# A change to a kernel

A Trainium2 kernel in raw Bass. Each change is traced through the code before it is run; then its result is given, and at the end why.

## The inputs

From the reference program:

~~~python
D_MODEL = 1024
BATCH = 1
SEQ = 512
DEPTH = 2
CTX_LEN = 256
GRID_W = 64
CHUNK = 64
CONV_W = 3
EPS = 1e-6
M_INIT = -1e30
N_MOD = 6
N_EVEN = (DEPTH + 1) // 2
N_ODD = DEPTH // 2
GLA_HEADS = 4
GLA_DK = D_MODEL // (2 * GLA_HEADS)
GLA_DV = D_MODEL // GLA_HEADS
GLA_QK = GLA_HEADS * GLA_DK
GLA_V = GLA_HEADS * GLA_DV
GLA_GATE_RANK = 16
GLA_GATE_TAU = 16.0
SSD_HEADDIM = 64
SSD_HEADS = D_MODEL // SSD_HEADDIM
SSD_STATE = 128
SSD_GROUPS = 2
SSD_INNER = SSD_HEADS * SSD_HEADDIM
SSD_BC = SSD_GROUPS * SSD_STATE
SSD_XBC = SSD_INNER + 2 * SSD_BC
A_SIZES = (GLA_QK, GLA_QK, GLA_V, GLA_V, 2 * GLA_GATE_RANK, SSD_INNER, SSD_XBC, 2 * SSD_HEADS)
A_SPLITS = [sum(A_SIZES[:i + 1]) for i in range(len(A_SIZES) - 1)]
A_IN = sum(A_SIZES)
A_MIX = GLA_V + SSD_INNER
MLSTM_INNER = 2 * D_MODEL
MLSTM_HEADS = 4
MLSTM_DH = MLSTM_INNER // MLSTM_HEADS
QKV_BLOCK = 4
D_FF = -(-(8 * D_MODEL) // (3 * 256)) * 256
kernel_name = 'hybrid_gla_ssd_mlstm_prefix_trunk'
~~~

The reference program's inputs, by name, type and shape:

~~~text
x: float32 [1, 512, 1024]
c: float32 [1, 1024]
ctx: float32 [1, 256, 1024]
c_ctx: float32 [1024]
w_mod: float32 [2, 1024, 6144]
b_mod: float32 [2, 6144]
norm_mix: float32 [2, 1024]
norm_ffn: float32 [2, 1024]
ffn_w1: float32 [2, 1024, 2816]
ffn_w3: float32 [2, 1024, 2816]
ffn_w2: float32 [2, 2816, 1024]
a_w_in: float32 [1, 1024, 5696]
a_gla_w_gate: float32 [1, 2, 16, 512]
a_gla_b_gate: float32 [1, 2, 512]
a_gla_norm: float32 [1, 256]
a_ssd_conv_w: float32 [1, 3, 1536]
a_ssd_conv_b: float32 [1, 1536]
a_ssd_A_log: float32 [1, 2, 16]
a_ssd_dt_bias: float32 [1, 2, 16]
a_ssd_D: float32 [1, 16]
a_ssd_norm: float32 [1, 1024]
a_w_out: float32 [1, 2048, 1024]
b_w_up: float32 [1, 1024, 4096]
b_conv_w: float32 [1, 3, 2048]
b_conv_b: float32 [1, 2048]
b_wq: float32 [1, 512, 4, 4]
b_wk: float32 [1, 512, 4, 4]
b_wv: float32 [1, 512, 4, 4]
b_w_if: float32 [1, 2, 6144, 8]
b_b_if: float32 [1, 2, 8]
b_mh_norm: float32 [1, 2048]
b_skip: float32 [1, 2048]
b_w_down: float32 [1, 2048, 1024]
final_norm: float32 [1024]
~~~

## The kernel

This version passes the check below. Parts that the changes do not touch are left out, as marked.

~~~python
from contextlib import ExitStack
import concourse.bass as bass
from concourse import mybir
F32 = mybir.dt.float32
F32R = mybir.dt.float32r
ALU = mybir.AluOpType
ACT = mybir.ActivationFunctionType
P = 128
D = 1024
KD = D // P
LAT = 512
CTX = 256
T = LAT + CTX
GRID_W = 64
GRID_H = LAT // GRID_W
# ... lines 16 to 21 left out
RING = 4
# ... lines 23 to 26 left out
SSD_HEADS = 16
ML_HEADS = 4
ML_DH = 512
Q0, K0, V0, G0, Z0, X0, B0, C0, PROJ0 = 0, 4, 8, 16, 24, 32, 40, 42, 44
COL_R = 3072
COL_Z = 3104
# ... lines 33 to 41 stand in the diff
MOD_UNITS = 12
MOD_LATE = 40
def table_rows():
    at = {}
# ... lines 46 to 48 left out
    for table, rows in ((1, t1), (2, t2)):
        n = 0
        for name, count in rows:
# ... lines 52 to 55 left out
ROWS = table_rows()
TABLE_LEN = [max(n + c for t, n, c in ROWS.values() if t == k) for k in range(3)]
def table_loads(a):
    def rows(w):
        while len(w.shape) > 1:
            w = w.rearrange("a b -> (a b)") if len(w.shape) == 2 else w.rearrange("a b c -> (a b c)")
        return w.rearrange("(r p) -> r p", p=P)
    sources = {"b_mod": a["b_mod"], "norm_mix": a["norm_mix"], "norm_ffn": a["norm_ffn"], "final_norm": a["final_norm"],
               "gla_b": a["a_gla_b_gate"], "gla_norm": a["a_gla_norm"], "conv_w": a["a_ssd_conv_w"],
               "conv_b": a["a_ssd_conv_b"], "ssd_norm": a["a_ssd_norm"], "c": a["c"], "c_ctx": a["c_ctx"],
               "m_conv_w": a["b_conv_w"], "m_conv_b": a["b_conv_b"], "mh_norm": a["b_mh_norm"], "skip": a["b_skip"]}
    return [(*ROWS[name][:2], rows(w)) for name, w in sources.items()]
def each_ring(eng, n0, count, body):
    first, last = n0 // RING, (n0 + count) // RING
    while first < min(2, last):
        for s in range(RING):
            body(first, s)
        first += 1
    if first < last:
        with eng.Fori(first, last) as r:
            for s in range(RING):
                body(r, s)
# ... lines 78 to 80 left out
    def __call__(self, ins, sem=None, wait=True):
        sem = sem or self.own
# ... lines 83 to 89 left out
    segs, n = {}, 0
    def seg(name, count, kt, w, col0=0, w_odd=None):
        nonlocal n
        assert n % RING == 0 and count % RING == 0
        n0 = n
# ... lines 95 to 100 left out
        segs[name] = (n0, count, kt, src)
# ... lines 102 to 123 left out
def trunk(nc, a, out):
    segs = weight_segments(a)
    base, end = -(-nc.sbuf_base // 32) * 32, nc.sbuf_usable_end
    with ExitStack() as stack:
        top = [base]
        def sem(name):
            return stack.enter_context(nc.semaphore(name))
        def sb(name, shape, dt=F32, offset=None):
            size = 4
            for d in shape[1:]:
                size *= d
            where = top[0] if offset is None else arena_at + offset
            if offset is None:
                top[0] += -(-size // 32) * 32
            assert where + size <= end, (name, where + size - end)
            return nc.alloc_sbuf_tensor_at(name, shape, dt, offset=where)
        def dram(name, shape):
            return nc.dram_tensor(name, shape, F32, kind="Internal").ap()
        xT_at = top[0]
        xT = sb("xT", [P, KD, T])
        act_hi_at = top[0]
        act_hi = sb("act_hi", [P, KD, T], F32R)
        act_lo_at = top[0]
        act_lo = sb("act_lo", [P, KD, T], F32R)
# ... lines 148 to 150 left out
        ident = sb("ident", [P, P])
# ... lines 152 to 158 left out
        rdiag = sb("rdiag", [P, T])
# ... lines 160 to 162 left out
        PS = stack.enter_context(nc.psum_tensor("PS", [P, 4096], F32))
        def slot(s):
            return PS[:, 1024 * s:1024 * s + T]
        def bank(b, n=512):
            return PS[:, 512 * b:512 * b + n]
# ... lines 168 to 177 left out
        proj0 = dram("proj0", (PROJ0, P, T))
# ... lines 179 to 181 left out
        mm_done = sem("mm_done")
        evac = sem("evac")
        act_ready = sem("act_ready")
        act_own, dve_own, pool_own = sem("act_own"), sem("dve_own"), sem("pool_own")
        tab_in, x_in, consts = sem("tab_in"), sem("x_in"), sem("consts")
        tab_tr, x_tr, x_put, c_silu, mod_mm, mod_put = (sem(n) for n in ("tab_tr", "x_tr", "x_put", "c_silu", "mod_mm", "mod_put"))
        tab_put = sem("tab_put")
        mod_in = [sem(f"mod_in{s}") for s in range(3)]
# ... lines 190 to 205 left out
        stage = sb("stage", [P, RING, T], offset=24576)
# ... lines 207 to 236 left out
        go2 = sb("go2", [P, 2, T], offset=64512)
# ... lines 238 to 244 stand in the diff
        y_ready, e4_done, kd_done, tr_done, tr_put, u_mm, s_done, sc_mm, a_done, o_mm, o_put, g_in, gsq_done, gfull = (
            sem("gla_" + n) for n in ("y_ready", "e4_done", "kd_done", "tr_done", "tr_put", "u_mm", "s_done", "sc_mm", "a_done",
                                      "o_mm", "o_put", "g_in", "gsq_done", "gfull"))
        wg_in, k2_done = sem("gla_wg_in"), sem("gla_k2_done")
# ... lines 249 to 291 stand in the diff
        hid_lo = sb("hid_lo", [P, 8, T], F32R, offset=36864)
# ... lines 293 to 371 left out
        SCORE_BANKS = (4, 5, 2, 3, 4, 5)
# ... lines 373 to 377 left out
        def diagonals(t, off, n, step):
            ap = t[:, off:off + P]
            return bass.AP(tensor=ap.tensor, offset=ap.offset, ap=[list(ap.ap[0]), [step, n], [1, P]])
# ... lines 381 to 384 left out
        def out_count(n, i):
            return 16 * sum(1 for m in range(MIX0, n) if MIXED[m - MIX0][0] != "x" and m % 2 == i)
# ... lines 387 to 389 left out
        READY = {name: KD * i for i, name in enumerate(("mix0", "gla", "ssd", "ffn0", "mix1", "ml0", "ml1", "ffn1"))}
# ... lines 391 to 394 left out
        def _(sp):
# ... lines 396 to 411 left out
            for name, (n0, count, kt, src) in segs.items():
                def load(r, s, kt=kt, src=src):
                    sp.wait_ge(w_split, r * RING + (s - RING + 1))
                    sp.dma_start(w_raw[:, s, 0:kt], src(r, s)).then_inc(w_in[s], 16)
                if name == "qkv":
# ... lines 417 to 424 left out
                    each_ring(sp, 2 * RING, 2 * RING, load_both)
                elif name == "mix":
                    wk = a["a_w_in"][0].rearrange("(k p) m -> p k m", p=P)
                    for i, (kind, j) in enumerate(MIXED):
                        n = n0 + i
# ... lines 430 to 435 stand in the diff
                            load(r, s)
                            if not (first and s < 2):
                                sp.wait_ge(mf_step, (r * RING + (s - LATE0 - 1)) * (2 * KD))
                            col = r * (RING * P) + (s + MOD_LATE - LATE0 - 48 * layer) * P
                            sp.dma_start(mf_ring[:, s % 2], wmods[layer][:, :, bass.ds(col, P)]).then_inc(mf_in[s % 2], 16)
# ... lines 441 to 451 left out
        def _(pool):
# ... lines 453 to 462 left out
            chain(pool.affine_select(out=tri[:, 1], in_=tri[:, 1], compare_op=ALU.is_ge, fill=0.0, base=0,
                                     pattern=[[-1, P]], channel_multiplier=1), consts)
# ... lines 465 to 473 left out
            for name, (n0, count, kt, src) in segs.items():
                if name == "mix":
                    pool.wait_ge(act_ready, READY["mix0"] + KD)
# ... lines 477 to 479 left out
                    pool.tensor_tensor(rd_lo[:], rd_raw[:], rd_hi[:].bitcast(F32), ALU.subtract).then_inc(rd_split, 1)
# ... lines 481 to 495 stand in the diff
                if name in ("mout0", "mout1"):
                    each_ring(pool, n0, RING, lambda r, s: split(r, s, kt))
                    for h in range(3) if name == "mout0" else (3,):
                        for d in range(2):
                            pool.wait_ge(de_done, DE_DONE0 + 2 * h + d + 1)
                            blocks = diagonals((Wf, Wb)[d][:].rearrange("p c t -> p (c t)"), 0, 4, LAT + P)
                            pool.affine_select(out=blocks, in_=blocks, compare_op=ALU.is_ge, fill=-1e30, base=0,
                                               pattern=[[0, 4], [1 - 2 * d, P]], channel_multiplier=2 * d - 1).then_inc(mk_done, 1)
# ... lines 504 to 516 left out
        def _(pe):
# ... lines 518 to 602 left out
            def project_unit(name, r, s, kt, hi, lo, n, ready, ready0, between=None, late=None):
                pe.wait_ge(w_split, r * RING + (s + 1))
                if not (isinstance(r, int) and r == 0):
                    pe.wait_ge(evac, r * RING + (s - RING + 1))
                    if name in WITH_MOD and not (isinstance(r, int) and r <= 1):
                        pe.wait_ge(m_put, r * RING + (s - 2 * RING + 1))
                if late == "late":
                    pe.wait_ge(mf_put, r * RING + (s - RING + 1 - LATE0))
                for k in range(kt):
                    if s == 0:
                        pe.wait_ge(ready, ready0 + k + 1)
                    last = tile_products(s, k, kt, hi, lo, n)
                    if between and k % 2 == 0:
                        between(k // 2)
                    if late and k in (4, 6):
                        late_columns(r, s, k)
                    if name in WITH_MOD and not (isinstance(r, int) and r == 0) and k % 2 == 0:
                        if k == 0:
                            pe.wait_ge(m_step, (r * RING + (s - RING + 1)) * (2 * KD))
                        m, v = k // 4, k // 2 % 2
                        pe.matmul(PS[:, mod_col(s) + k // 2:mod_col(s) + k // 2 + 1], m_acc[:, s % 2, v, m * P:m * P + P],
                                  ones[:, 0:1], start=False, stop=False, skip_group_check=True)
                last.then_inc(mm_done, 1)
# ... lines 626 to 789 left out
                out_products(k, (0, 1))
# ... lines 791 to 800 stand in the diff
            for d in range(2):
# ... lines 802 to 817 stand in the diff
                        for c in range(2):
                            last = pe.matmul(out[:, c * CTX:c * CTX + CTX], B[:, LAT + c * P:LAT + c * P + P], C[:, LAT:T],
                                             start=True, stop=True)
                    else:
                        for c in range(2):
# ... lines 823 to 885 stand in the diff
                rstd_spread(T, 2 + g, (rdiag, rdiag2)[g])
            project("out1", act_hi, act_lo, T, act_ready, READY["ssd"], together=2)
            def norm_products(name, n):
                pe.wait_ge(evac, segs[{"ffn0": "up00", "mix1": "xm", "ffn1": "up10"}.get(name, "end")][0])
# ... lines 890 to 1044 left out
        def _(act):
# ... lines 1046 to 1064 left out
            def norm(name, n, layer, which, permute=False):
# ... lines 1066 to 1070 left out
                for k in range(KD):
# ... lines 1072 to 1075 left out
                    for c0, c1, col in parts:
                        src, dst = nt[:, k % 2, c0:c1], nh[:, k % 2, c0:c1]
                        if permute and col == 0:
                            src = src.rearrange("p (r c) -> p r c", c=GRID_W)
                            dst = dst.rearrange("p (c r) -> p r c", r=GRID_H)
                        chain(act.activation(dst, src, ACT.Identity, scale=mscale[:, layer, which, k, col:col + 1],
                                             bias=modv[:, mod(layer, 3 * which, k), col:col + 1]), nh_done)
# ... lines 1083 to 1086 left out
            for u in range(4):
                act.wait_ge(mod_mm, u + 1)
                act.activation(mrow[:, 512 * u:512 * u + 512], bank(MOD_BANKS[u])[0:2], ACT.Copy).then_inc(mrow_put, 1)
            act.wait_ge(mod_put, 1)
            norm("mix0", T, 0, 0)
            win = a["a_w_in"][0].rearrange("(k p) m -> p k m", p=P)
# ... lines 1093 to 1098 stand in the diff
                    act.wait_ge(st_out[s], r * 16)
                act.activation(stage[:, s], slot(s), func).then_inc(evac, 1)
                act.wait_ge(evac, r * RING + (s + 1))
                act.dma_start(proj0[bass.ds(r * RING + (s + tile0), 1)].rearrange("a p t -> p (a t)"), stage[:, s]).then_inc(st_out[s], 16)
            each_ring(act, segs["qkv"][0], 16, lambda r, s: to_stage(r, s, ACT.Copy, 0))
# ... lines 1104 to 1135 left out
            def output_copy(h, i):
                c = CHUNKS[0][i]
                act.wait_ge(o_mm, 6 * h + i + 1)
                act.activation(oT[:, :, c * P:c * P + P], bank(6 + i % 2, 2 * P).rearrange("p (v t) -> p v t", v=2),
                               ACT.Copy).then_inc(o_put, 1)
            def evacuate(n):
                kind, j = MIXED[n - MIX0]
                act.wait_ge(mm_done, n + 1)
                if n - 2 >= MIX0:
                    before, i = MIXED[n - 2 - MIX0]
                    if before == "x":
# ... lines 1147 to 1153 stand in the diff
            def conv_silu(j):
                act.wait_ge(conv_step, 5 * (j + 1))
                act.activation(stage[:, 2 + j % 2], stage[:, 2 + j % 2], ACT.Silu).then_inc(silu_done, 1)
                act.wait_ge(silu_done, j + 1)
                act.dma_start(proj0[X0 + j], stage[:, 2 + j % 2]).then_inc(b_out[2 + j % 2], 16)
# ... lines 1159 to 1161 left out
            for h in range(GLA_HEADS):
                first = MIX0 + 1 + 7 * h
# ... lines 1164 to 1194 left out
                for t in range(2):
                    i, n = (first + t) % 2, first + t
                    act.wait_ge(b_out[i], out_count(n + 1, i))
                    act.dma_start(ga[:, t], proj0[G0 + 2 * h + t]).then_inc(g_in, 16)
                if h + 1 < GLA_HEADS:
                    load_head(h + 1)
# ... lines 1201 to 1207 stand in the diff
                    act.wait_ge(go_out, 16 * 6)
                    for k in range(4):
# ... lines 1210 to 1215 stand in the diff
                act.wait_ge(o_put, 6 * h + 6)
# ... lines 1217 to 1220 left out
                evacuate(first + 5)
# ... lines 1222 to 1234 left out
                else:
                    for k in range(3, 6):
                        src = go4[:, k] if k < 4 else go2[:, k - 4]
                        act.activation(act_hi[:, k], src, ACT.Copy).then_inc(nhi_done, 1)
                    for t in range(2):
                        act.wait_ge(gfull, 2 * h + t + 1)
                        act.activation(act_hi[:, 2 * h + t], oT[:, t], ACT.Copy).then_inc(nhi_done, 1)
                    conv_silu(3 * h + 1)
# ... lines 1243 to 1267 stand in the diff
                act.wait_ge(r_nbd, d + 1)
                end = T - 1 if d == 0 else LAT
                chain(act.activation(r_al[:, d], r_nb[:, d, LAT:T], ACT.Exp, bias=Grow[:, d, end:end + 1]), r_ald)
# ... lines 1271 to 1341 stand in the diff
                root(T, 4 * P, 2 + g, g)
            for g in range(2):
                for t in range(4 * g, 4 * g + 4):
                    act.wait_ge(yn_done, t + 1)
                    act.activation(act_hi[:, t], yT[:, t], ACT.Copy).then_inc(nhi_done, 1)
            def hidden(layer, n):
                for g in range(3):
                    n0, count = segs[f"up{layer}{g}"][:2]
# ... lines 1350 to 1524 left out
        def _(dve):
# ... lines 1526 to 1809 left out
            residual("out0", 0, 2, T, tiles=(0, 1))
            chain(dve.scalar_tensor_tensor(r_p[:], r_p[:], 1.0, r_e[:], ALU.add, ALU.mult))
            chain(dve.scalar_tensor_tensor(r_zz[:], r_p[:], 2.0, r_zz[:], ALU.mult, ALU.add))
            chain(dve.tensor_scalar(r_ab[:], r_zz[:], 1e-19, None, ALU.max), r_dt)
            dve.wait_ge(r_ez, 2)
            chain(dve.tensor_scalar(r_zz[:], r_zz[:], rowc[:, 2:3], -1.0, ALU.mult, ALU.mult))
            for d in range(2):
                for c0, c1 in ((0, LAT), (LAT, T)):
                    src, dst = r_zz[:, c0:c1], Grow[:, d, c0:c1]
# ... lines 1819 to 1854 stand in the diff
                    dve.wait_ge(s_mm, p - 1)
                for d in range(2):
                    w = al[:, d, :, 16 * d + 2 * p:16 * d + 2 * p + 2].unsqueeze(3).broadcast_to([P, 2, 2, 64])
                    dve.tensor_tensor(xal[:, p % 2, :, d].rearrange("p c (h f) -> p c h f", h=2),
                                      xtok[:, p % 2, 4:6].rearrange("p c (h f) -> p c h f", h=2), w, ALU.mult).then_inc(xal_done, 1)
# ... lines 1860 to 1891 stand in the diff
            for g in range(2):
                rstd_diagonal(T, g, (rdiag, rdiag2)[g])
# ... lines 1894 to 1903 left out
            def ffn(layer, n):
                for g in range(3):
                    n0, count = segs[f"up{layer}{g}"][:2]
# ... lines 1907 to 2134 left out
~~~

## The check

Each version is built for the chip and then run in the instruction-level simulator with its race detector on. The run must end, and the outputs must be finite and agree with the reference within bounds. A version can fail by a data race, a semaphore race, a deadlock, NaN or inf, wrong values, a read of memory that it has not written, or a refusal by the build. The simulator fills memory that was never written with NaN and refuses most reads of bytes that still belong to an earlier tile. The race detector takes semaphore waits and drains, with what follows from them, as order. Queue order serves between TensorE's matmuls and transposes, except in the row-tile case below; on another engine it does not order a compute instruction's write after an earlier compute instruction's read, whatever the distance. It also counts as data races, when nothing orders them, two engines on one PSUM bank and 32-partition quadrant, reads included; two matmuls from different row tiles of one tiling mode into one bank and quadrant; and two Pool instructions in which different Q7 cores both read or both write the same 16 partitions, the cores being counted from each operand's start partition. A wait on an engine's compute instruction covers its earlier compute instructions. Most reads of SBUF or PSUM bytes last written under another tensor's name are refused, padding included.

## Change 1, to the kernel above

~~~diff
--- before.py
+++ after.py
@@ -33,9 +33,10 @@
 COL_DT = 5664
 MIXED = [("z", 0)]
 for _h in range(GLA_HEADS):
-    MIXED += [("g", 2 * _h), ("g", 2 * _h + 1), ("z", 2 * _h + 1), ("x", 3 * _h), ("x", 3 * _h + 1), ("x", 3 * _h + 2)]
+    MIXED += [("g", 2 * _h), ("g", 2 * _h + 1), ("x", 3 * _h), ("z", 2 * _h + 1), ("x", 3 * _h + 1)]
     if _h < 3:
         MIXED += [("z", 2 * _h + 2)]
+    MIXED += [("x", 3 * _h + 2)]
 MIX0 = 16
 PROJ_TILE = {"g": G0, "z": Z0, "x": X0}
 PROJ_COL = {"g": 16 * P, "z": COL_Z, "x": COL_Z + 8 * P}
@@ -238,7 +239,7 @@
         xT_d, go_d = dram("xT_d", (KD, P, T)), dram("go_d", (6, P, T))
         x_sp, x_rl, go_out, go_in = sem("x_sp"), sem("x_rl"), sem("gla_go_out"), sem("gla_go_in")
         b_out = [sem(f"b_out{i}") for i in range(4)]
-        g_silu, z_silu = sem("gla_g_silu"), sem("ssd_z_silu")
+        g_silu = sem("gla_g_silu")
         hq_in, wg_zero, gate_mm, abs_done, min_done, ln_done, g_ready, x_ready, e0_done, qd_done, e1_done, e3_done = (
             sem("gla_" + n) for n in ("hq_in", "wg_zero", "gate_mm", "abs_done", "min_done", "ln_done", "g_ready", "x_ready",
                                       "e0_done", "qd_done", "e1_done", "e3_done"))
@@ -249,43 +250,52 @@
         CHUNKS = ((4, 5, 0, 1, 2, 3), (5, 4, 3, 2, 1, 0))
         KD_ORDER = [(d, CHUNKS[d][i]) for i in range(5) for d in range(2)]
         PAIRS = SSD_HEADS // 2
-        DL, DC, DB = 0, 4 * LAT, 4 * LAT + 2 * CTX
-        Dm = sb("Dm", [P, 2, DB + 6 * P], offset=0)
-        cb = sb("cb", [P, DB], offset=26624)
-        Grow = sb("Grow", [32, 2, T], offset=36864)
-        xt = sb("xt", [P, 2, T], offset=43008)
-        xtok = sb("xtok", [P, 2, 6, P], offset=49152)
-        sz = sb("sz", [P, 2, T], offset=55296)
-        bct = sb("bct", [P, 2, T], offset=61440)
-        Btok = sb("Btok", [P, 2, P], offset=67584)
-        nb = sb("nb", [P, 2, 6, 32], offset=68608)
-        al = sb("al", [P, 2, 2, 32], offset=70144)
-        ssS = sb("ssS", [P, 2, 2, P], offset=70656)
-        xal = sb("xal", [P, 2, 2, 2, P], offset=72704)
-        dcol = sb("dcol", [P, PAIRS], offset=76800)
-        rowc = sb("rowc", [32, 4], offset=76832)
-        Cb = [nc.alloc_sbuf_tensor_at("Cb0", [P, 2, LAT], F32, offset=act_hi_at + 2 * DB * 4),
-              sb("Cb1", [P, 2, LAT], offset=76864)]
-        Mm = nc.alloc_sbuf_tensor_at("Mm", [P, 2, DB], F32, offset=act_hi_at)
+        DL, DC, DM = 0, 4 * LAT, 4 * LAT + 2 * CTX
+        cb = nc.alloc_sbuf_tensor_at("cb", [P, DM], F32, offset=act_hi_at)
+        Dm = [sb(f"Dm{i}", [P, DM], offset=4 * DM * i) for i in range(3)]
+        Dm.append(nc.alloc_sbuf_tensor_at("Dm3", [P, DM], F32, offset=act_hi_at + 4 * DM))
+        xal = nc.alloc_sbuf_tensor_at("xal", [P, 2, 2, 2, P], F32, offset=act_hi_at + 8 * DM)
+        Db = sb("Db", [P, 2, T], offset=30720)
+        rows = sb("rows", [P, 2, 2, T], offset=36864)
+        Cb = sb("Cb", [P, 2, 2, LAT], offset=49152)
+        xt = sb("xt", [P, 2, T], offset=57344)
+        xtok = sb("xtok", [P, 2, 6, P], offset=63488)
+        bct = sb("bct", [P, 2, T], offset=69632)
+        Btok = sb("Btok", [P, 2, P], offset=75776)
+        nb = sb("nb", [P, 2, 6, 32], offset=76800)
+        al = sb("al", [P, 2, 2, 32], offset=78336)
+        ssS = sb("ssS", [P, 2, 2, P], offset=78848)
+        dcol = sb("dcol", [P, PAIRS], offset=81952)
+        rowc = sb("rowc", [32, 4], offset=81984)
+        g_d = dram("g_d", (2, SSD_HEADS, T))
         rdiag2 = sb("rdiag2", [P, T], offset=12288)
         snacc = [sb("snacc0", [P, T], offset=0), sb("snacc1", [P, T], offset=3072)]
         ssq = sb("ssq", [P, 2, T], offset=6144)
         yT = nc.alloc_sbuf_tensor_at("yT", [P, KD, T], F32, offset=act_lo_at)
+        Grow = sb("Grow", [32, 2, T], offset=24576)
         r_ab = sb("r_ab", [32, T], offset=0)
         r_e = sb("r_e", [32, T], offset=3072)
         r_s2 = sb("r_s2", [32, T], offset=6144)
         r_p = sb("r_p", [32, T], offset=9216)
         r_zz = sb("r_zz", [32, T], offset=12288)
         r_ln = sb("r_ln", [32, T], offset=18432)
-        r_nb = sb("r_nb", [32, 2, T], offset=43008)
-        r_al = sb("r_al", [32, 2, CTX], offset=49152)
-        row_in, r_ez, r_dt, r_lnd, r_nbd, r_ald, ct_mm, ct_put, bc_in, cb_mm, cb_put, xt_in, xt_tr, xt_put, xal_done, s_mm = (
+        r_nb = sb("r_nb", [32, 2, T], offset=49152)
+        r_al = sb("r_al", [32, 2, CTX], offset=55296)
+        row_in, r_ez, r_dt, r_lnd, r_nbd, r_ald, ct_mm, ct_put, bc_in, cb_mm, cb_put, xt_tr, xt_put, xal_done, s_mm = (
             sem("ssd_" + n) for n in ("row_in", "r_ez", "r_dt", "r_lnd", "r_nbd", "r_ald", "ct_mm", "ct_put", "bc_in", "cb_mm",
-                                      "cb_put", "xt_in", "xt_tr", "xt_put", "xal_done", "s_mm"))
-        ss_put, rows_mm, exp_done, mask_done, m_done, cbeta_done, y_mm, y_put, y_done, ysq_done, ysum = (
-            sem("ssd_" + n) for n in ("ss_put", "rows_mm", "exp_done", "mask_done", "m_done", "cbeta_done", "y_mm", "y_put", "y_done",
+                                      "cb_put", "xt_tr", "xt_put", "xal_done", "s_mm"))
+        r_grow = sem("ssd_r_grow")
+        xt_in = [sem(f"ssd_xt_in{i}") for i in range(2)]
+        g_out, G_OUT0 = x_in, 32
+        z_back, Z_BACK0 = tab_in, 16 * len(table_loads(a))
+        b1_in, B1_IN0 = mod_in[0], 32
+        rows_in, ROWS_IN0 = mod_in[1:3], 16
+        cb_exp, CB_EXP0 = x_tr, 12
+        cb_read, CB_READ0 = x_put, 12
+        ss_put, exp_done, mask_done, m_done, cbeta_done, y_mm, y_put, y_done, ysq_done, ysum = (
+            sem("ssd_" + n) for n in ("ss_put", "exp_done", "mask_done", "m_done", "cbeta_done", "y_mm", "y_put", "y_done",
                                       "ysq_done", "ysum"))
-        yn_done, e_done, rows_read = sem("ssd_yn_done"), sem("ssd_e_done"), sem("ssd_rows_read")
+        yn_done = sem("ssd_yn_done")
         fsg = sb("fsg", [P, 2, T], offset=0)
         fhp = sb("fhp", [P, 2, T], offset=6144)
         hid_hi = sb("hid_hi", [P, 8, T], F32R, offset=12288)
@@ -430,6 +440,37 @@
                         col = PROJ_COL[kind] + j * P
                         sp.wait_ge(w_split, n - RING + 1)
                         sp.dma_start(w_raw[:, n % RING], wk[:, :, col:col + P]).then_inc(w_in[n % RING], 16)
+                elif name == "out1":
+                    sp.wait_ge(r_grow, 4)
+                    for d in range(2):
+                        sp.dma_start(g_d[d], Grow[16 * d:16 * d + 16, d, :]).then_inc(g_out, 16)
+                    for i in range(4):
+                        sp.wait_ge(b_out[i], out_count(segs["out0"][0], i) if i < 2 else 96)
+                    for k, tile in enumerate((B0, C0)):
+                        sp.dma_start(bct[:, k], proj0[tile]).then_inc(bc_in, 16)
+                    for p in range(2):
+                        sp.dma_start(xt[:, p], proj0[X0 + p]).then_inc(xt_in[p], 16)
+                    sp.wait_ge(g_out, G_OUT0 + 32)
+                    def load_rows(h):
+                        src = bass.AP(tensor=g_d.tensor, offset=g_d.offset + h * T, ap=[[0, P], [SSD_HEADS * T, 2], [1, T]])
+                        sp.dma_start(rows[:, h % 2], src).then_inc(rows_in[h % 2], 16)
+                    load_rows(0)
+                    load_rows(1)
+                    sp.dma_start(rdiag[:], proj0[C0 + 1]).then_inc(b1_in, 16)
+                    each_ring(sp, n0, RING, load)
+                    sp.wait_ge(mm_done, n0)
+                    for p in range(PAIRS):
+                        sp.dma_start(yT[:, p], proj0[Z0 + p]).then_inc(z_back, 16)
+                    sp.wait_ge(cb_mm, 6)
+                    sp.dma_start(bct[:, 0], proj0[B0 + 1]).then_inc(b1_in, 16)
+                    for h in range(2, SSD_HEADS):
+                        sp.wait_ge(exp_done, 2 * h - 2)
+                        load_rows(h)
+                        if h % 2 and h > 3:
+                            p = h // 2
+                            sp.wait_ge(y_done, p - 1)
+                            sp.dma_start(xt[:, p % 2], proj0[X0 + p]).then_inc(xt_in[p % 2], 16)
+                    each_ring(sp, n0 + RING, count - RING, load)
                 elif name in ("up00", "down00", "up01", "down01", "up02"):
                     def with_mod(layer, first=False):
                         def body(r, s):
@@ -481,15 +522,14 @@
                 if name == "out1":
                     each_ring(pool, n0, RING, lambda r, s: split(r, s, kt))
                     for h in range(SSD_HEADS):
-                        d = Dm[:, h % 2]
-                        pool.wait_ge(e_done, 2 * h + 1)
+                        pool.wait_ge(exp_done, 2 * h + 1)
                         for off, n, step in ((DL, 4, LAT + P), (DC, 2, CTX + P)):
-                            blocks = diagonals(d, off, n, step)
-                            pool.affine_select(out=blocks, in_=blocks, compare_op=ALU.is_ge, fill=-1e30, base=0,
+                            blocks = diagonals(Dm[h % 4], off, n, step)
+                            pool.affine_select(out=blocks, in_=blocks, compare_op=ALU.is_ge, fill=0.0, base=0,
                                                pattern=[[0, n], [1, P]], channel_multiplier=-1).then_inc(mask_done, 1)
-                        pool.wait_ge(e_done, 2 * h + 2)
-                        blocks = diagonals(d, DB, 6, P)
-                        pool.affine_select(out=blocks, in_=blocks, compare_op=ALU.is_ge, fill=-1e30, base=0,
+                        pool.wait_ge(exp_done, 2 * h + 2)
+                        blocks = diagonals(Db[:, h % 2], 0, 6, P)
+                        pool.affine_select(out=blocks, in_=blocks, compare_op=ALU.is_ge, fill=0.0, base=0,
                                            pattern=[[0, 6], [-1, P]], channel_multiplier=1).then_inc(mask_done, 1)
                     each_ring(pool, n0 + RING, count - RING, lambda r, s: split(r, s, kt))
                     continue
@@ -791,10 +831,11 @@
             pe.wait_ge(gfull, 8)
             for s in (2, 3):
                 project_unit("out0", n0 // RING, s, KD, act_hi, act_lo, T, act_ready, READY["gla"])
-            each_ring(pe, n0 + RING, RING, lambda r, s: project_unit("out0", r, s, KD, act_hi, act_lo, T, act_ready, READY["gla"]))
-            pe.wait_ge(evac, segs["out1"][0])
+            for s in (0, 1):
+                project_unit("out0", n0 // RING + 1, s, KD, act_hi, act_lo, T, act_ready, READY["gla"])
             pe.wait_ge(r_nbd, 2)
             pe.wait_ge(r_ald, 2)
+            pe.wait_ge(evac, n0 + 4)
             for d in range(2):
                 for c in range(6):
                     pe.transpose(bank(6)[:, (6 * d + c) * 32:(6 * d + c) * 32 + 32], r_nb[:, d, c * P:c * P + P], ident[0:32, 0:32])
@@ -802,16 +843,20 @@
                 for c in range(2):
                     last = pe.transpose(bank(7)[:, (2 * d + c) * 32:(2 * d + c) * 32 + 32], r_al[:, d, c * P:c * P + P], ident[0:32, 0:32])
             last.then_inc(ct_mm, 1)
+            project_unit("out0", n0 // RING + 1, 2, KD, act_hi, act_lo, T, act_ready, READY["gla"])
+            pe.wait_ge(ct_put, 2)
+            project_unit("out0", n0 // RING + 1, 3, KD, act_hi, act_lo, T, act_ready, READY["gla"])
             def group_products(g):
-                pe.wait_ge(bc_in, 32 * (g + 1))
-                pe.wait_ge(ct_put, 2)
                 if g:
-                    pe.wait_ge(xt_put, 4 * g)
-                    pe.wait_ge(ss_put, 4 * g)
+                    pe.wait_ge(b1_in, B1_IN0 + 32)
+                    pe.wait_ge(ss_put, 4)
+                else:
+                    pe.wait_ge(bc_in, 32)
+                    pe.wait_ge(evac, segs["out1"][0] - 1)
                 for i in range(6):
                     if 6 * g + i >= 2:
                         pe.wait_ge(cb_put, 6 * g + i - 1)
-                    B, C, out = bct[:, 0], bct[:, 1], bank(6 + i % 2)
+                    B, C, out = bct[:, 0], rdiag if g else bct[:, 1], bank(4 + i % 2)
                     if i < 4:
                         last = pe.matmul(out[:], B[:, i * P:i * P + P], C[:, 0:LAT], start=True, stop=True)
                     elif i == 4:
@@ -823,63 +868,56 @@
                             last = pe.transpose(out[:, c * P:c * P + P], B[:, LAT + c * P:LAT + c * P + P], ident[:])
                     last.then_inc(cb_mm, 1)
             def x_transposes(p):
-                pe.wait_ge(xt_in, 32 * (p + 1))
-                if p % 4 == 0:
-                    pe.wait_ge(cb_put, 6 * (p // 4 + 1))
+                pe.wait_ge(xt_in[p % 2], 16 * (p // 2 + 1))
                 if p:
-                    pe.wait_ge(ss_put, p)
+                    pe.wait_ge(xt_put, p)
+                else:
+                    pe.wait_ge(evac, segs["out1"][0])
                 for c in range(6):
                     last = pe.transpose(slot(3)[:, c * P:c * P + P], xt[:, p % 2, c * P:c * P + P], ident[:])
                 last.then_inc(xt_tr, 1)
             def states(p):
                 pe.wait_ge(xal_done, 2 * p + 2)
-                pe.wait_ge(xt_put, p + 1)
+                pe.wait_ge(cb_put, 6 * (p // 4 + 1))
+                if p:
+                    pe.wait_ge(ss_put, p)
                 for c in range(2):
-                    last = pe.matmul(bank(6)[:, 0:2 * P], Btok[:, c], xal[:, p % 2, c].rearrange("t d f -> t (d f)"),
+                    last = pe.matmul(bank(5)[:, 0:2 * P], Btok[:, c], xal[:, p % 2, c].rearrange("t d f -> t (d f)"),
                                      start=c == 0, stop=c == 1)
                 last.then_inc(s_mm, 1)
-            def rows(h):
-                for d in range(2):
-                    if h:
-                        pe.wait_ge(rows_read, 2 * h - 1 + d)
-                    for c0, c1 in ((0, 512), (512, 768)):
-                        r = 16 * d + h
-                        last = pe.matmul(slot(d)[:, c0:c1], ident[0:32, r:r + 1].broadcast_to([32, P]), Grow[:, d, c0:c1],
-                                         start=True, stop=True)
-                    last.then_inc(rows_mm, 1)
-            def head_products(h):
-                p, f = h // 2, h % 2 * 64
-                pe.wait_ge(m_done, h + 1)
-                pe.wait_ge(cbeta_done, h + 1)
-                pe.wait_ge(xt_put, p + 1)
+            def pair_products(p):
+                y = slot(p % 2)
+                pe.wait_ge(cbeta_done, 2 * p + 2)
                 pe.wait_ge(ss_put, p + 1)
-                if p and h % 2 == 0:
-                    pe.wait_ge(y_put, p)
-                y, d = slot(2)[f:f + 64], Mm[:, h % 2]
+                if p >= 2:
+                    pe.wait_ge(y_put, p - 1)
+                for k in range(2):
+                    for f in range(2):
+                        last = pe.matmul(y[64 * f:64 * f + 64, 0:LAT], ssS[:, p % 2, k, 64 * f:64 * f + 64], Cb[:, f, k],
+                                         start=k == 0, stop=False)
+                last.then_inc(cb_read, 1)
+                if p == 3:
+                    group_products(1)
+                pe.wait_ge(m_done, 2 * p + 2)
                 for c in range(4):
-                    pe.matmul(y[:, 0:LAT], xtok[:, p % 2, c, f:f + 64], d[:, c * LAT:c * LAT + LAT], start=c == 0, stop=False)
-                for k in range(2):
-                    pe.matmul(y[:, 0:LAT], ssS[:, p % 2, k, f:f + 64], Cb[h % 2][:, k], start=False, stop=k == 1)
+                    for f in range(2):
+                        pe.matmul(y[64 * f:64 * f + 64, 0:LAT], xtok[:, p % 2, c, 64 * f:64 * f + 64],
+                                  Dm[(2 * p + f) % 4][:, c * LAT:c * LAT + LAT], start=False, stop=c == 3)
                 for c in range(2):
-                    last = pe.matmul(y[:, LAT:T], xtok[:, p % 2, 4 + c, f:f + 64], d[:, DC + c * CTX:DC + c * CTX + CTX],
-                                     start=c == 0, stop=c == 1)
+                    for f in range(2):
+                        last = pe.matmul(y[64 * f:64 * f + 64, LAT:T], xtok[:, p % 2, 4 + c, 64 * f:64 * f + 64],
+                                         Dm[(2 * p + f) % 4][:, DC + c * CTX:DC + c * CTX + CTX], start=c == 0, stop=c == 1)
                 last.then_inc(y_mm, 1)
             group_products(0)
             x_transposes(0)
-            rows(0)
-            rows(1)
-            for h in range(SSD_HEADS):
-                if h + 2 < SSD_HEADS and h + 1 != 8:
-                    rows(h + 2)
-                if h % 2 == 0:
-                    states(h // 2)
-                head_products(h)
-                if h + 1 == 8:
-                    group_products(1)
-                if h % 2 and h + 1 < SSD_HEADS:
-                    x_transposes(h // 2 + 1)
-                if h + 1 == 8:
-                    rows(9)
+            x_transposes(1)
+            states(0)
+            for p in range(PAIRS):
+                pair_products(p)
+                if p + 1 < PAIRS:
+                    states(p + 1)
+                if p + 2 < PAIRS:
+                    x_transposes(p + 2)
             for g in range(2):
                 rstd_sums(snacc[g], T, 2 + g)
             for g in range(2):
@@ -1093,6 +1131,12 @@
             act.wait_ge(act_ready, READY["mix0"] + KD)
             act.dma_start(rd_raw[:, :, 0:64], win[:, :, COL_R:COL_R + 64]).then_inc(rd_in, 16)
             act.dma_start(rd_raw[:, :, 64:128], win[:, :, COL_DT - 32:COL_DT + 32]).then_inc(rd_in, 16)
+            act.dma_start(rowc[:, 0:1], a["a_ssd_dt_bias"][0].rearrange("d (h o) -> (d h) o", o=1)).then_inc(row_in, 16)
+            act.dma_start(rowc[:, 1:2], a["a_ssd_A_log"][0].rearrange("d (h o) -> (d h) o", o=1)).then_inc(row_in, 16)
+            for f in range(2):
+                src = a["a_ssd_D"][0]
+                act.dma_start(dcol[64 * f:64 * f + 64, :], bass.AP(tensor=src.tensor, offset=src.offset + f, ap=[[0, 64], [2, PAIRS]]),
+                              allow_slow_non_contiguous=True).then_inc(row_in, 16)
             def to_stage(r, s, func, tile0):
                 act.wait_ge(mm_done, r * RING + (s + 1))
                 if not (isinstance(r, int) and r == 0):
@@ -1147,7 +1191,7 @@
                         act.wait_ge(conv_step, 5 * (i + 1))
                     else:
                         act.wait_ge(b_out[n % 2], out_count(n, n % 2))
-                act.activation(stage[:, n % 2], slot((n + 1) % 2), ACT.Copy).then_inc(evac, 1)
+                act.activation(stage[:, n % 2], slot((n + 1) % 2), ACT.Silu if kind == "z" else ACT.Copy).then_inc(evac, 1)
                 if kind != "x":
                     act.wait_ge(evac, n + 1)
                     act.dma_start(proj0[PROJ_TILE[kind] + j], stage[:, n % 2]).then_inc(b_out[n % 2], 16)
@@ -1201,7 +1245,6 @@
                     load_gate_weights(h + 1)
                 else:
                     act.dma_start(xT[:], xT_d.rearrange("k p t -> p k t")).then_inc(x_rl, 16)
-                evacuate(first + 4)
                 output_copy(h, 0)
                 if h + 1 == GLA_HEADS:
                     act.wait_ge(sc_mm, 24)
@@ -1210,6 +1253,7 @@
                         act.dma_start(go4[:, k], go_d[k]).then_inc(go_in, 16)
                 for i in range(1, 6):
                     output_copy(h, i)
+                evacuate(first + 4)
                 if h + 1 == GLA_HEADS:
                     for k in range(2):
                         act.dma_start(go2[:, k], go_d[4 + k]).then_inc(go_in, 16)
@@ -1243,25 +1287,10 @@
                     conv_silu(3 * h + 2)
             act.wait_ge(act_ready, READY["gla"] + KD)
             act.wait_ge(o_mm, 24)
-            act.dma_start(rowc[:, 0:1], a["a_ssd_dt_bias"][0].rearrange("d (h o) -> (d h) o", o=1)).then_inc(row_in, 16)
-            act.dma_start(rowc[:, 1:2], a["a_ssd_A_log"][0].rearrange("d (h o) -> (d h) o", o=1)).then_inc(row_in, 16)
-            for f in range(2):
-                src = a["a_ssd_D"][0]
-                act.dma_start(dcol[64 * f:64 * f + 64, :], bass.AP(tensor=src.tensor, offset=src.offset + f, ap=[[0, 64], [2, PAIRS]]),
-                              allow_slow_non_contiguous=True).then_inc(row_in, 16)
             act.wait_ge(row_in, 64)
             chain(act.activation(r_ab[:], dtT[:], ACT.Abs, bias=rowc[:, 0:1]))
             chain(act.activation(r_e[:], r_ab[:], ACT.Exp, scale=-1.0), r_ez)
             chain(act.activation(rowc[:, 2:3], rowc[:, 1:2], ACT.Exp), r_ez)
-            def load_group(g):
-                for k, tile in enumerate((B0 + g, C0 + g)):
-                    act.dma_start(bct[:, k], proj0[tile]).then_inc(bc_in, 16)
-            def load_pair(p):
-                act.dma_start(xt[:, p % 2], proj0[X0 + p]).then_inc(xt_in, 16)
-                act.dma_start(sz[:, p % 2], proj0[Z0 + p]).then_inc(xt_in, 16)
-            for i in range(4):
-                act.wait_ge(b_out[i], out_count(segs["out0"][0], i) if i < 2 else 96)
-            load_group(0)
             act.wait_ge(r_dt, 1)
             chain(act.activation(r_ln[:], r_ab[:], ACT.Ln), r_lnd)
             for d in range(2):
@@ -1271,71 +1300,61 @@
             act.wait_ge(ct_mm, 1)
             chain(act.activation(nb[:].rearrange("p d c r -> p (d c r)"), bank(6, 384), ACT.Copy), ct_put)
             chain(act.activation(al[:].rearrange("p d c r -> p (d c r)"), bank(7, 128), ACT.Copy), ct_put)
-            load_pair(0)
             def group_copies(g):
                 if g:
                     act.wait_ge(m_done, 8 * g)
                     act.wait_ge(s_mm, 4 * g)
                 for i in range(6):
                     act.wait_ge(cb_mm, 6 * g + i + 1)
-                    src = bank(6 + i % 2, 512 if i < 5 else 256)
+                    src = bank(4 + i % 2, 512 if i < 5 else 256)
                     dst = cb[:, i * LAT:i * LAT + LAT] if i < 5 else Btok[:].rearrange("p c n -> p (c n)")
                     act.activation(dst, src, ACT.Copy).then_inc(cb_put, 1)
             def x_copies(p):
                 act.wait_ge(xt_tr, p + 1)
                 act.activation(xtok[:, p % 2].rearrange("p c f -> p (c f)"), slot(3), ACT.Copy).then_inc(xt_put, 1)
             def decays(h):
-                D = Dm[:, h % 2]
+                D, b, row = Dm[h % 4], Db[:, h % 2], rows[:, h % 2]
+                act.wait_ge(rows_in[h % 2], ROWS_IN0 + 16 * (h // 2 + 1))
+                if h >= 2:
+                    act.wait_ge(cb_read, CB_READ0 + h // 2)
+                act.activation(Cb[:, h % 2], row[:, :, 0:LAT], ACT.Exp).then_inc(cb_exp, 1)
+                if h >= 4:
+                    act.wait_ge(y_mm, h // 2 - 1)
+                for c in range(6):
+                    lo, hi, off = (0, 4, DL + c * LAT) if c < 4 else (4, 6, DC + (c - 4) * CTX)
+                    ins = act.activation(D[:, off + (c - lo) * P:off + (hi - lo) * P], row[:, 0, c * P:hi * P], ACT.Exp,
+                                         bias=nb[:, 0, c, h:h + 1])
+                ins.then_inc(exp_done, 1)
                 if h >= 2:
                     act.wait_ge(m_done, h - 1)
-                for d in range(2):
-                    act.wait_ge(e_done, 2 * h + d + 1)
-                    row, r = slot(d), 16 * d + h
-                    todo = []
-                    for c in range(6):
-                        lo, hi, off = (0, 4, DL + c * LAT) if c < 4 else (4, 6, DC + (c - 4) * CTX)
-                        if d == 0 and c + 1 < hi:
-                            todo.append((off + (c + 1 - lo) * P, c + 1, hi, c))
-                        elif d == 1 and c > lo:
-                            todo.append((off, lo, c, c))
-                    for off, i0, i1, c in todo:
-                        act.activation(D[:, off:off + (i1 - i0) * P], row[:, i0 * P:i1 * P], ACT.Exp, bias=nb[:, d, c, r:r + 1])
-                    if h >= 2 and d == 0:
-                        act.wait_ge(y_mm, h - 1)
-                    act.activation(Cb[h % 2][:, d], row[:, 0:LAT], ACT.Exp).then_inc(rows_read, 1)
-                act.wait_ge(mask_done, 3 * h + 3)
-                for k, (off, n, step) in enumerate(((DL, 4, LAT + P), (DC, 2, CTX + P), (DB, 6, P))):
-                    blocks = diagonals(D, off, n, step)
-                    act.activation(blocks, blocks, ACT.Exp).then_inc(exp_done, 1)
-            def gate_z(p):
-                act.wait_ge(xt_in, 32 * (p + 1))
-                act.activation(sz[:, p % 2], sz[:, p % 2], ACT.Silu).then_inc(z_silu, 1)
+                for c in range(6):
+                    lo, off = (0, DL + c * LAT) if c < 4 else (4, DC + (c - 4) * CTX)
+                    bias = nb[:, 1, c, 16 + h:17 + h]
+                    ins = act.activation(b[:, c * P:c * P + P], row[:, 1, c * P:c * P + P], ACT.Exp, bias=bias)
+                    if c > lo:
+                        ins = act.activation(D[:, off:off + (c - lo) * P], row[:, 1, lo * P:c * P], ACT.Exp, bias=bias)
+                ins.then_inc(exp_done, 1)
             def square(p):
                 act.wait_ge(y_done, p + 1)
                 dst = snacc[p // 4][:] if p % 4 == 0 else ssq[:, p % 2]
                 if p >= 3:
                     act.wait_ge(ysum, (p - 2) - (p - 2) // 4)
                 act.activation(dst, yT[:, p], ACT.Square).then_inc(ysq_done, 1)
+            decays(0)
+            decays(1)
             act.wait_ge(mm_done, segs["out1"][0])
             group_copies(0)
             x_copies(0)
-            for h in range(SSD_HEADS):
-                decays(h)
-                if h % 2 == 0 and h:
-                    x_copies(h // 2)
-                if h % 2 == 0:
-                    gate_z(h // 2)
-                if h + 1 == 8:
-                    act.wait_ge(cbeta_done, 8)
-                    load_group(1)
-                if h % 2 and h + 1 < SSD_HEADS:
-                    if h >= 2:
-                        act.wait_ge(y_done, h // 2)
-                        act.wait_ge(xt_tr, h // 2)
-                    load_pair(h // 2 + 1)
-                if h + 1 == 8:
+            x_copies(1)
+            decays(2)
+            decays(3)
+            for p in range(2, PAIRS):
+                decays(2 * p)
+                x_copies(p)
+                if p == 4:
                     group_copies(1)
-            act.wait_ge(m_done, SSD_HEADS)
+                decays(2 * p + 1)
+            act.wait_ge(y_mm, PAIRS - 1)
             for p in range(PAIRS):
                 square(p)
             for g in range(2):
@@ -1819,36 +1838,29 @@
                     if d:
                         src, dst = src[:, ::-1], dst[:, ::-1]
                     one = ones[0:32, 0:1].broadcast_to([32, c1 - c0])
-                    chain(dve.tensor_tensor_scan(dst, one, src, 0.0, ALU.mult, ALU.add))
+                    chain(dve.tensor_tensor_scan(dst, one, src, 0.0, ALU.mult, ALU.add), r_grow)
             dve.wait_ge(r_lnd, 1)
             for d in range(2):
                 chain(dve.tensor_tensor(r_nb[:, d], r_ln[:], Grow[:, d], ALU.subtract), r_nbd)
             residual("out0", 0, 2, T, tiles=range(2, 8))
-            def exponents(h):
-                D = Dm[:, h % 2]
-                if h >= 2:
-                    dve.wait_ge(m_done, h - 1)
-                for d in range(2):
-                    dve.wait_ge(rows_mm, 2 * h + d + 1)
-                    r = 16 * d + h
-                    parts = ((DL, 0, 4, LAT + P), (DC, 4, 6, CTX + P)) if d == 0 else ((DB, 0, 6, P),)
-                    for off, c0, c1, step in parts:
-                        ins = dve.tensor_tensor(diagonals(D, off, c1 - c0, step), slot(d)[:, c0 * P:c1 * P].rearrange("p (c t) -> p c t", t=P),
-                                                nb[:, d, c0:c1, r:r + 1].broadcast_to([P, c1 - c0, P]), ALU.add)
-                    ins.then_inc(e_done, 1)
             def head_weights(h):
-                D = Dm[:, h % 2]
-                dve.wait_ge(exp_done, 3 * h + 3)
+                D, b = Dm[h % 4], Db[:, h % 2]
+                dve.wait_ge(cb_exp, CB_EXP0 + h + 1)
+                c = Cb[:, h % 2]
+                C = bct[:, 1, 0:LAT] if h < 8 else rdiag[:, 0:LAT]
+                if h == 0:
+                    dve.wait_ge(bc_in, 32)
+                if h == 8:
+                    dve.wait_ge(b1_in, B1_IN0 + 32)
+                dve.tensor_tensor(c, c, C.unsqueeze(1).broadcast_to([P, 2, LAT]), ALU.mult).then_inc(cbeta_done, 1)
+                dve.wait_ge(mask_done, 3 * h + 3)
+                f, x = diagonals(D, DL, 4, LAT + P), diagonals(b, 0, 4, P)
+                dve.tensor_tensor(f, f, x, ALU.add).then_inc(dve_own, 1)
+                f, x = diagonals(D, DC, 2, CTX + P), diagonals(b, 4 * P, 2, P)
+                chain.n[dve_own] += 1
+                chain(dve.tensor_tensor(f, f, x, ALU.add))
                 dve.wait_ge(cb_put, 6 * (h // 8) + 6)
-                f, b = diagonals(D, DL, 4, LAT + P), diagonals(D, DB, 4, P)
-                chain(dve.tensor_tensor(f, f, b, ALU.add))
-                f, b = diagonals(D, DC, 2, CTX + P), diagonals(D, DB + 4 * P, 2, P)
-                chain(dve.tensor_tensor(f, f, b, ALU.add))
-                if h >= 2:
-                    dve.wait_ge(y_mm, h - 1)
-                dve.tensor_tensor(Mm[:, h % 2], D[:, 0:DB], cb[:], ALU.mult).then_inc(m_done, 1)
-                c = Cb[h % 2][:]
-                dve.tensor_tensor(c, c, bct[:, 1, 0:LAT].unsqueeze(1).broadcast_to([P, 2, LAT]), ALU.mult).then_inc(cbeta_done, 1)
+                dve.tensor_tensor(D[:], D[:], cb[:], ALU.mult).then_inc(m_done, 1)
             def weighted_x(p):
                 dve.wait_ge(xt_put, p + 1)
                 if p >= 2:
@@ -1860,32 +1872,34 @@
             def state_copy(p):
                 dve.wait_ge(s_mm, p + 1)
                 if p >= 2:
-                    dve.wait_ge(y_mm, 2 * p - 2)
-                dve.tensor_copy(ssS[:, p % 2].rearrange("p d f -> p (d f)"), bank(6, 2 * P)).then_inc(ss_put, 1)
+                    dve.wait_ge(y_mm, p - 1)
+                dve.tensor_copy(ssS[:, p % 2].rearrange("p d f -> p (d f)"), bank(5, 2 * P)).then_inc(ss_put, 1)
             def output(p):
-                dve.wait_ge(y_mm, 2 * p + 2)
-                chain(dve.scalar_tensor_tensor(yT[:, p], xt[:, p % 2], dcol[:, p:p + 1], slot(2), ALU.mult, ALU.add), y_put)
-                dve.wait_ge(z_silu, p + 1)
-                chain(dve.tensor_tensor(yT[:, p], yT[:, p], sz[:, p % 2], ALU.mult), y_done)
+                dve.wait_ge(y_mm, p + 1)
+                chain(dve.scalar_tensor_tensor(xt[:, p % 2], xt[:, p % 2], dcol[:, p:p + 1], slot(p % 2), ALU.mult, ALU.add), y_put)
+                dve.wait_ge(z_back, Z_BACK0 + 16 * PAIRS)
+                chain(dve.tensor_tensor(yT[:, p], yT[:, p], xt[:, p % 2], ALU.mult), y_done)
             def add_square(p):
                 dve.wait_ge(ysq_done, p + 1)
                 if p % 4:
                     chain(dve.tensor_tensor(snacc[p // 4][:], snacc[p // 4][:], ssq[:, p % 2], ALU.add), ysum)
-            dve.wait_ge(ct_put, 2)
-            exponents(0)
-            exponents(1)
-            for h in range(SSD_HEADS):
-                head_weights(h)
-                if h % 2 == 0:
-                    weighted_x(h // 2)
-                    if h:
-                        output(h // 2 - 1)
-                if h + 2 < SSD_HEADS:
-                    exponents(h + 2)
-                if h % 2 == 0:
-                    state_copy(h // 2)
+            for p in range(PAIRS):
+                head_weights(2 * p)
+                if p == 0:
+                    dve.wait_ge(ct_put, 2)
+                    weighted_x(0)
+                else:
+                    state_copy(p)
+                    output(p - 1)
+                head_weights(2 * p + 1)
+                if p == 0:
+                    state_copy(0)
+                if p + 1 < PAIRS:
+                    weighted_x(p + 1)
+            for p in range(PAIRS - 2):
+                add_square(p)
             output(7)
-            for p in range(PAIRS):
+            for p in range(PAIRS - 2, PAIRS):
                 add_square(p)
             for g in range(2):
                 dve.drain().then_inc(sum_done, 1)
~~~

### Trace

1. Hunks in order.
- MIXED: x moves to first place after the g pair, z follows, the third x goes last.
- z_silu is dropped.
- Arena is re-laid: cb, Dm3, xal in act_hi; Dm0-2, Db, rows, Cb, xt, xtok, bct, Btok, nb, al, ssS; Grow at 24576; DRAM g_d; reused semaphores x_in, tab_in, mod_in, x_tr, x_put.
- SP: spills Grow, loads bct, xt, rows, rdiag, yT.
- Pool: masks after Exp with fill 0.0.
- PE: ct transposes inside out0; groups on banks 4/5, states on bank 5, pairs on slots 0/1.
- ACT: early rowc/dcol, Silu in `evacuate`, evacuate(first+4) later, new `decays`, squares after y_mm 7.
- DVE: r_grow, new `head_weights`, `output`, loop.

2. Bytes. DM = 2560 floats = 10240 B. Dm0-2 end at 30720, Db 36864, rows 49152, Cb 57344, xt 63488, xtok 69632, bct 75776, Btok 76800, nb 78336, al 78848, ssS 80896; dcol 81952, rowc ends at 82000. In act_hi: cb 0, Dm3 10240, xal 20480 to 24576, exactly 8*768*4. No overlap. The arena limit and the early neighbours of dcol are not printed.

3. MIXED: 3*7+6+1 = 28 units, n = 16..43, z and g still 16. Can the ga wait on b_out be met by the z store? z now sits at first+3, sharing parity with g at first+1; evacuate(first+3) finds g two back and waits `out_count(n, n % 2)`, so the g store landed before. evacuate(first+4) now follows output_copy(h,5). Whether PE's left-out interleave needs it sooner cannot be read.

4. Grow at 24576..30720 is stage slots 0 and 1. For h=3 the units are g38 g39 x40 z41 x42 x43. evacuate(43) waits z41's store, and 42 waits x40's conv. DVE's scans follow the conv work that needed evac 44. Dm2 later covers Grow: SP's spill is closed by `g_out, G_OUT0 + 32` before rows load; DVE and ACT reads by r_nbd/r_ald, then ct_mm, before decays(2).

5. SP loads start after r_grow 4, which follows residual tiles 0 and 1, hence full act_ready for out0; go2 under bct is dead. Source proj0 tiles are covered by the four b_out waits. g_d source [[0,P],[16T,2],[1,T]] at h*T picks rows h and 16+h, matching `16 * d + h`. Rows reuse: load h waits exp_done 2h-2, meaning decays(h-2) ended. yT loads wait mm_done for all out0, so act_lo is free. B1 waits cb_mm 6; C1 goes to rdiag, leaving C0 for heads 0..7. Bases 32/32/16/12/12 rest on unseen earlier counts; four mod units over three slots give 32, 16, 16.

6. out0 and ct. Units use slot s. PE waits evac n0+4 before writing banks 6 and 7, so slot 3 is empty; ct_put 2 precedes the unit in slot 3. Is there a cycle? DVE does residual 0,1, then r_nbd, then tiles 2,3, while PE has already issued ring 1's s=0,1. None. decays(0) and decays(1) then write Dm0/Dm1 over r_ab..r_zz and part of r_ln; those reads ended before r_nbd and ct_mm.

7. Banks. group 0 needs evac 51: slot 2 drained. x_transposes(0) needs evac 52: slot 3 drained, slots 0 and 1 too. states(0) waits cb_put 6 before bank 5, and states(p) waits ss_put p. Pair p waits y_put p-1 for its slot. Two halves write partitions 0-63 and 64-127 with start at k=0 each; the Trainium skill's PSUM page puts the clearing at bank times written quadrants, so neither half clears the other. Contexts lie in the slot's second bank, opened at c==0.

8. decays indices. c=1: D[512+128 : 512+512] from row[128:512], forward with diagonal; reverse fills D[512:640] and b[128:256]. c=5: D[2304+128:2560], reverse D[2304:2432]. All 2560 columns are written. Pool masks diagonals while ACT fills the lower blocks: disjoint. Third mask waits exp_done 2h+2, so mask_done 3h+3 covers ACT's last writes before DVE's full multiply.

9. Reuse, h=4: Dm0 waits y_mm 1, Db m_done 3, Cb cb_read 14. h=9: y_mm 3, m_done 8, cb_read 16. h=15: y_mm 6, m_done 14, cb_read 19. Each matches the last reader. xtok at x_copies(p) follows y_mm p-1 inside decays(2p); ssS waits y_mm p-1; xal waits s_mm p-1.

10. Deadlock at the turn? Pair 3 issues group_products(1), whose i=2 needs cb_put 7. ACT first runs decays(8): y_mm 3, cb_read 16 (already incremented by pair 3's first part), m_done 7. x_copies(4) needs xt_tr 5, issued before pair 3. That needs SP's xt load at h=9: exp_done 16 and y_done 3. y_done 3 needs state_copy(3), whose states(3) precedes x_transposes(4). group_copies(1) then needs m_done 8 and s_mm 4, both reachable. ss_put 4 protects bank 5. The chain is acyclic. At h=5, rows 5 load before the y_done 1 wait, so decays(5) is served.

11. DVE order: cbeta needs bc_in 32 or, at h=8, b1_in 64. The two diagonal adds touch disjoint columns; the wait on the second covers the first. `chain.n[dve_own] += 1` leans on a class body left out. `output` works in xt in place; SP reloads xt only after y_done p-1. The removed z_silu wait is replaced by z_back: stored z is already Silu'd.

12. Mask after Exp: the unwanted triangle is exp of a positive difference and may reach inf. Can it reach an add? `affine_select` with fill 0.0 replaces, it does not multiply, and mask_done is awaited before the add. Finite output follows; whether inf appears on the way depends on unprinted inputs.

13. Tail. Squares after y_mm 7 write 0..12288, in Dm0/Dm1, last read by pair 6 (heads 12, 13); pair 7 uses Dm2 and Dm3. ysum waits: p=5 needs 3, p=7 needs 4 (adds 1,2,3,5). DVE adds 0..5 before output(7), and squares 0..5 need only y_done 6. rdiag is rewritten after y_mm 8. act_hi copies wait yn_done, after every cb and Dm3 read.

14. No fault follows from the printed lines. The riskiest new access is group_products(1) inside an open pair 3, closed by banks 4/5 with `ss_put, 4` and by cb_read preceding it. Residual doubts are overflow before the mask and the unseen GLA interleave. The forecast is that it passes.

Verdict before the run: it passes the check (chance of passing: 75 in 100).

### Result

The version produced NaN or inf.

~~~text
NonfiniteError: dt.float32@rows_107_set+640:[[3072, 128], [1, 128]]_acted has 92 nonfinite elements, 0.5615234375%
~~~

## Trying a fix

Step 12 named this overflow and called it harmless. The message stops on `rows`, element 640: `decays`' forward `Exp`, block c=5 of an even head, with 92 nonfinite results. The check refuses them there, before any mask. A repair must mask both directions' diagonal exponents before `Exp`, on Pool.

~~~diff
--- before.py
+++ after.py
@@ -523,12 +523,18 @@
                     each_ring(pool, n0, RING, lambda r, s: split(r, s, kt))
                     for h in range(SSD_HEADS):
-                        pool.wait_ge(exp_done, 2 * h + 1)
-                        for off, n, step in ((DL, 4, LAT + P), (DC, 2, CTX + P)):
-                            blocks = diagonals(Dm[h % 4], off, n, step)
-                            pool.affine_select(out=blocks, in_=blocks, compare_op=ALU.is_ge, fill=0.0, base=0,
+                        if h == 0:
+                            pool.wait_ge(mm_done, n0)
+                            pool.wait_ge(evac, n0)
+                        pool.wait_ge(rows_in[h % 2], ROWS_IN0 + 16 * (h // 2 + 1))
+                        if h >= 4:
+                            pool.wait_ge(y_mm, h // 2 - 1)
+                        for off, col, n, step in ((DL, 0, 4, LAT + P), (DC, LAT, 2, CTX + P)):
+                            pool.affine_select(out=diagonals(Dm[h % 4], off, n, step), in_=diagonals(rows[:, h % 2, 0], col, n, P),
+                                               compare_op=ALU.is_ge, fill=-1e30, base=0,
                                                pattern=[[0, n], [1, P]], channel_multiplier=-1).then_inc(mask_done, 1)
-                        pool.wait_ge(exp_done, 2 * h + 2)
-                        blocks = diagonals(Db[:, h % 2], 0, 6, P)
-                        pool.affine_select(out=blocks, in_=blocks, compare_op=ALU.is_ge, fill=0.0, base=0,
+                        if h >= 2:
+                            pool.wait_ge(m_done, h - 1)
+                        pool.affine_select(out=diagonals(Db[:, h % 2], 0, 6, P), in_=diagonals(rows[:, h % 2, 1], 0, 6, P),
+                                           compare_op=ALU.is_ge, fill=-1e30, base=0,
                                            pattern=[[0, 6], [-1, P]], channel_multiplier=1).then_inc(mask_done, 1)
                     each_ring(pool, n0 + RING, count - RING, lambda r, s: split(r, s, kt))
@@ -1321,15 +1327,19 @@
                 if h >= 4:
                     act.wait_ge(y_mm, h // 2 - 1)
+                act.wait_ge(mask_done, 3 * h + 2)
                 for c in range(6):
                     lo, hi, off = (0, 4, DL + c * LAT) if c < 4 else (4, 6, DC + (c - 4) * CTX)
-                    ins = act.activation(D[:, off + (c - lo) * P:off + (hi - lo) * P], row[:, 0, c * P:hi * P], ACT.Exp,
-                                         bias=nb[:, 0, c, h:h + 1])
+                    at, bias = off + (c - lo) * P, nb[:, 0, c, h:h + 1]
+                    if c + 1 < hi:
+                        act.activation(D[:, at + P:off + (hi - lo) * P], row[:, 0, (c + 1) * P:hi * P], ACT.Exp, bias=bias)
+                    ins = act.activation(D[:, at:at + P], D[:, at:at + P], ACT.Exp, bias=bias)
                 ins.then_inc(exp_done, 1)
                 if h >= 2:
                     act.wait_ge(m_done, h - 1)
+                act.wait_ge(mask_done, 3 * h + 3)
                 for c in range(6):
                     lo, off = (0, DL + c * LAT) if c < 4 else (4, DC + (c - 4) * CTX)
                     bias = nb[:, 1, c, 16 + h:17 + h]
-                    ins = act.activation(b[:, c * P:c * P + P], row[:, 1, c * P:c * P + P], ACT.Exp, bias=bias)
+                    ins = act.activation(b[:, c * P:c * P + P], b[:, c * P:c * P + P], ACT.Exp, bias=bias)
                     if c > lo:
                         ins = act.activation(D[:, off:off + (c - lo) * P], row[:, 1, lo * P:c * P], ACT.Exp, bias=bias)
@@ -1854,5 +1864,5 @@
                     dve.wait_ge(b1_in, B1_IN0 + 32)
                 dve.tensor_tensor(c, c, C.unsqueeze(1).broadcast_to([P, 2, LAT]), ALU.mult).then_inc(cbeta_done, 1)
-                dve.wait_ge(mask_done, 3 * h + 3)
+                dve.wait_ge(exp_done, 2 * h + 2)
                 f, x = diagonals(D, DL, 4, LAT + P), diagonals(b, 0, 4, P)
                 dve.tensor_tensor(f, f, x, ALU.add).then_inc(dve_own, 1)
~~~

`Exp` now meets either a causal exponent or -1e30, so every result stays finite. Pool reads `rows` before `mask_done`, and SP reloads them only after the later `exp_done`; `y_mm` and `m_done` guard both outputs. New risks are Pool's wait for the end of `out0`, its left-out `split` waits, and `affine_select` between two tensors. No cycle is visible, but faults first reached after head 0 may still show. Chance of passing: 70 in 100.

The patched version passed the check.

The run confirms that no `Exp` result is nonfinite once Pool puts -1e30 in place first (the patched version was not run on a chip). The patch masks both directions; the message reported only the forward one. The try said that a repair must mask on Pool, but that is one repair, and the run does not show that no other would do. ACT's new waits on `mask_done` give up the overlap of most of `decays(0)` and `decays(1)` with the end of `out0`, since Pool masks only after that end. The `split` waits ahead of Pool's masks are left out.

## Why change 1 failed

The rule comes from the check and the message: an inf that an ACT `Exp` writes fails the run, even where a later select would discard it. The replaced kernel protected these lines by selecting with `fill=-1e30` before `Exp` and exponentiating into `Dm` only off-diagonal blocks straight from the rows. On a chip the infs lie only in the triangle that the select replaces before any add, so harm is unlikely (not run).

The trace in hindsight. Step 12 reached the place and closed it wrongly. It wrote that the unwanted triangle "may reach inf", then tested only whether inf reaches an add, and left the rest with "whether inf appears on the way depends on unprinted inputs". Step 14 demoted this to a residual doubt and forecast a pass, although an inf on the way, written by `Exp`, is itself a failure under this check.

The diff showed the danger. The removed `todo` ranges skipped the diagonals, and the removed selects used `fill=-1e30` ahead of `act.activation(blocks, blocks, ACT.Exp)`. The new code moves Exp ahead of the mask, and `tensor_tensor_scan` accumulates one-signed terms, so up to 127 of them add to a positive exponent. The input magnitudes are not printed, which limits certainty but did not justify treating the loss of the guard as harmless.

Step 8 checked the c=1 and c=5 ranges only for coverage, not for the sign of the exponent. The patched version fills the same columns and differs at the diagonals, which it masks before Exp.

To carry over. When a change moves a mask from before an ACT activation that can overflow to after it, as here from before Exp (fill −1e30) to after it (fill 0.0), check the sign and size of the inputs in the masked part, because the activation's own output must be finite under this check even if a later select discards it.
